# A change to a kernel

A Trainium2 kernel in Tile for eight cores. Each change is traced through the code before it is run; then its result is given, and at the end why.

## The inputs

From the reference program:

~~~python
D_MODEL = 1024
BATCH = 1
SEQ = 1024
DEPTH = 1
D_HEAD = 64
A_WIDTH = D_MODEL // 4
B_HEADS = (D_MODEL // 2) // D_HEAD
B_WIDTH = B_HEADS * D_HEAD
C_WIDTH = D_MODEL // 4
D_MIX = A_WIDTH + B_WIDTH + C_WIDTH
SPLIT_SIZES = (A_WIDTH, A_WIDTH, A_WIDTH,
               B_WIDTH, B_WIDTH, B_WIDTH,
               C_WIDTH, C_WIDTH)
IN_COLS = sum(SPLIT_SIZES)
DILATED_BRANCHES = ((128, 1), (512, 4), (2048, 16))
BLK = 128
NUM_BUCKETS = 32
MAX_DISTANCE = 2048
SHORT_CONV = 3
CONFORMER_CONV = 31
FFN_CONV = 3
D_FF = ((8 * D_MODEL // 3 + 127) // 128) * 128
EPS = 1e-6
NEG = -1e30
kernel_name = 'hybrid_shortconv_dilatedattn_conformer_trunk'
_drawn_inputs = setup_float32
def setup_float32(seed: int = 0) -> dict:
    key = jax.random.key(0)
    ks = jax.random.split(key, 20)
    f32 = jnp.float32
    def nrm(k, shape, scale):
        return jax.random.normal(k, shape, f32) * scale
    return {
        'x': nrm(ks[0], (BATCH, SEQ, D_MODEL), 1.0),
        'norm_mix_g': 1.0 + nrm(ks[1], (DEPTH, D_MODEL), 0.02),
        'w_in': nrm(ks[2], (DEPTH, D_MODEL, IN_COLS), D_MODEL ** -0.5),
        'conv_a_w': nrm(ks[3], (DEPTH, SHORT_CONV, A_WIDTH), SHORT_CONV ** -0.5),
        'conv_c_w': nrm(ks[4], (DEPTH, CONFORMER_CONV, C_WIDTH), CONFORMER_CONV ** -0.5),
        'conv_c_b': nrm(ks[5], (DEPTH, C_WIDTH), 0.02),
        'ln_c_g': 1.0 + nrm(ks[6], (DEPTH, C_WIDTH), 0.02),
        'ln_c_b': nrm(ks[7], (DEPTH, C_WIDTH), 0.02),
        'out_norm_g': 1.0 + nrm(ks[8], (DEPTH, D_MIX), 0.02),
        'w_out': nrm(ks[9], (DEPTH, D_MIX, D_MODEL), D_MIX ** -0.5),
        'norm_ffn_g': 1.0 + nrm(ks[10], (DEPTH, D_MODEL), 0.02),
        'w_up': nrm(ks[11], (DEPTH, D_MODEL, 2 * D_FF), D_MODEL ** -0.5),
        'conv_f_w': nrm(ks[12], (DEPTH, FFN_CONV, 2 * D_FF), FFN_CONV ** -0.5),
        'w_down': nrm(ks[13], (DEPTH, D_FF, D_MODEL), D_FF ** -0.5),
        'rel_bias': nrm(ks[14], (NUM_BUCKETS, B_HEADS), 0.5),
        'final_g': 1.0 + nrm(ks[15], (D_MODEL,), 0.02),
    }
def setup_float32(seed=0):
    import zlib
    import numpy as np
    out = dict(_drawn_inputs(seed))
    spreads = {}
    factors = {'conv_c_b': 3.675,
     'ln_c_g': 5.919,
     'ln_c_b': 7.292,
     'out_norm_g': 3.947,
     'norm_ffn_g': 5.157,
     'final_g': 2.867}
    for name, (base, spread) in spreads.items():
        noise = np.random.default_rng([zlib.crc32(name.encode()), seed]).standard_normal(out[name].shape)
        drawn = base * np.exp(spread * noise) if base else spread * noise
        out[name] = __import__('jax').numpy.asarray(drawn.astype(out[name].dtype))
    for name, factor in factors.items():
        out[name] = (out[name] * factor).astype(out[name].dtype)
    return out
def setup_inputs():
    return {k: jnp.asarray(v).astype(jnp.bfloat16) for k, v in setup_float32(0).items()}
~~~

## The kernel

This version passes the check below. Parts that the changes do not touch are left out, as marked.

~~~python
import math
import ml_dtypes
import numpy as np
import concourse.bass as bass
import concourse.tile as tile
from concourse import mybir
from concourse.libnrt import PhysicalAddress, get_dma_mask_from_physical, logical_to_physical_core_id
BF = mybir.dt.bfloat16
F32 = mybir.dt.float32
AF = mybir.ActivationFunctionType
ALU = mybir.AluOpType
AX = mybir.AxisListType
NEG = -1e30
EPS = 1e-6
S = 1024
D = 1024
DFF = 2816
L1, L3 = 383, 255
def input_shard_spec():
    return {}
def _bucket(dist):
    d = np.maximum(dist, 1).astype(np.float32)
    large = 16 + (np.log(d / np.float32(16)) / np.float32(math.log(128.0)) * np.float32(16)).astype(np.int32)
    large = np.minimum(large, 31)
    return np.where(dist < 16, dist, large)
def _onehots():
    cols = []
    for dil in (1, 4):
        m = np.arange(L1)
        for rel in (255 - m, m - 127):
            cols.append((rel, (rel >= 0) & (rel <= 128), dil))
    m = np.arange(L1)
    m3 = np.arange(L3)
    for rel in (127 - m3, m3 - 127):
        cols.append((rel, (rel >= 0) & (rel % 2 == 0), 8))
    out = []
    for rel, ok, dil in cols:
        b = _bucket(np.maximum(rel, 0) * dil)
        a = np.zeros((33, rel.size), np.float32)
        for c in range(rel.size):
            if ok[c]:
                a[b[c], c] = 1.0
            else:
                a[32, c] = NEG
        out.append(a)
    return out
def _consts():
    ident = np.eye(128, dtype=np.float32)
    p = np.arange(128)
    i32 = (p[:, None] % 32 == np.arange(32)[None]).astype(np.float32)
    i16 = (p[:, None] % 16 == np.arange(16)[None]).astype(np.float32)
    m2 = (p[:, None] // 32 == np.arange(4)[None]).astype(np.float32)
    m3 = (p[:, None] // 16 == np.arange(8)[None]).astype(np.float32)
    return np.concatenate(
        [ident, -ident[::-1], i32, i16, m2, m3], axis=1
    ).astype(ml_dtypes.bfloat16)
def kernel(tc, ins, outs):
# ... lines 58 to 64 left out
    oh = _onehots()[::2]
    oh.append(np.zeros((33, -sum(a.shape[1] for a in oh) % 128), np.float32))
    ohw = sum(a.shape[1] for a in oh)
    oh_t = nc.inline_tensor(np.concatenate(oh, axis=1).astype(ml_dtypes.bfloat16), name="c_oh")
    cst_t = nc.inline_tensor(_consts(), name="c_cst")
    hm = np.ones((8, 128), np.float32)
    hm[0] = 0
    hm_t = nc.inline_tensor(hm, name="c_hm")
    scr = nc.dram_tensor("c_scr", [1, ohw], BF)
    I32 = mybir.dt.int32
    scv = nc.dram_tensor("c_scv", [S, 64], BF)
    pid = nc.sync.partition_id()
    from contextlib import ExitStack
    with ExitStack() as st:
        pool = st.enter_context(tc.sbuf_pool(name="main", bufs=1))
        psum = st.enter_context(tc.psum_pool(name="ps", bufs=6))
        psacc = st.enter_context(tc.psum_pool(name="psacc", bufs=1))
        early_cm = ExitStack()
        early = early_cm.enter_context(tc.sbuf_pool(name="early", bufs=1))
        def PS(shape, dt=F32, name="ps"):
            return psum.tile(shape, dt, name=name, tag="ps")
        MS = mybir.EngineType
        ms1 = ExitStack()
        ms1.enter_context(tc.manual_schedule(engines={MS.PE, MS.Activation, MS.DVE, MS.Pool, MS.SP}))
        rb = pool.tile([33, 1], BF, name="rb")
        nc.vector.memset(rb[32:33, :], 1.0)
        xts = []
        xT = early.tile([128, 8, 32 + S], BF, name="xT")
        vec = early.tile([70, 128], BF, name="vec")
        vecb = early.tile([28, 128], BF, name="vecb")
        cfl = pool.tile([44, 3, 128], BF, name="cf")
        VO = {}
        rows = [0, 0]
        def vrow(eng, which, nm, src, n):
            t = (vec, vecb)[which]
            r = rows[which]
            eng.dma_start(out=t[r : r + n, :], in_=src)
            VO[nm] = (which, r)
            rows[which] += n
        wqkv = early.tile([128, 8, 192], BF, name="wqkv")
        oht = early.tile([33, ohw], BF, name="oht")
        idn = pool.tile([128, 316], BF, name="idn")
        A23 = early.tile([128, 1552], BF, name="A23")
# ... lines 108 to 112 left out
        def load_x(i):
            xt = early.tile([128, D], BF, name="xt", tag="xt", bufs=8)
            nc.sync.dma_start(out=xt[:], in_=x[128 * i : 128 * i + 128, :])
            xts.append(xt)
        load_x(0)
        nc.sync.dma_start(out=idn[:], in_=cst_t[:, :])
# ... lines 119 to 125 left out
        def load_wqkv(j):
            nc.sync.dma_start(
                out=wqkv[:, :, 64 * j : 64 * j + 64],
                in_=w_in[:, :, bass.ds(pid * 64 + 768 + 512 * j, 64)],
            )
# ... lines 131 to 135 left out
        hmask = pool.tile([128, 1], F32, name="hmask")
        nc.sync.dma_start(out=hmask[:], in_=hm_t[bass.ds(pid, 1), :].rearrange("a p -> p a"))
        Rr = early.tile([128, 32 + S], F32, name="Rr")
        ones = pool.tile([128, 4, 128], BF, name="ones")
# ... lines 140 to 143 left out
        one1 = pool.tile([128, 1], F32, name="one1")
# ... lines 145 to 148 left out
        oT = [psacc.tile([128, 512], F32, name=f"oT{i}") for i in range(2)]
        def warm(n):
            wt = PS([128, 512], name="warm")
            for _ in range(n):
                nc.tensor.matmul(wt[:], lhsT=ones[:, 3, :], rhs=ones[:].rearrange("p a b -> p (a b)"), start=True, stop=True, skip_group_check=True)
        w_c = early.tile([128, 8, 512], BF, name="w_c")
        w_a = early.tile([128, 8, 768], BF, name="w_a")
        dg = early.tile([128, 62, 128], BF, name="dg")
        P1 = early.tile([128, 8, 256], BF, name="P1")
        P2a = early.tile([128, 4, 256], BF, name="P2a")
        P2b = early.tile([128, 4, 128], BF, name="P2b")
        P3 = early.tile([128, 8, 128], BF, name="P3")
        PT = [early.tile([128, 8, 128], BF, name=f"PT{i}") for i in range(5)]
        qa = early.tile([65, S], BF, name="qa")
        ka = early.tile([65, S], BF, name="ka")
        Vb = []
        for b in range(3):
            vb = early.tile([128, 8, 128], BF, name=f"V{b}")
# ... lines 167 to 170 left out
        onec = pool.tile([128, 3], BF, name="onec")
# ... lines 172 to 174 left out
        gate = pool.tile([64, 2], BF, name="gate")
        ysend = pool.tile([64, 8, 130], BF, name="ysend")
        yrecv = pool.tile([128, 8, 130], BF, name="yrecv")
        nc.vector.memset(ysend[:, 0, 0:2], 0.0)
        mhalf = pool.tile([128, 4], F32, name="mhalf")
        nc.gpsimd.memset(mhalf[:], -0.5)
        cmat = pool.tile([128, 2, 128], BF, name="cmat")
        nc.gpsimd.memset(cmat[:, 1, :], -1.0 / 256)
        warm(4)
        gfin = pool.tile([128, D], BF, name="gfin")
        wup01 = pool.tile([128, 2, 8, 2, 256], BF, name="wup01", tag="gather")
        wup = []
        def load_wup(t, c):
            for hf in range(2):
                o = hf * DFF + 256 * c
                nc.sync.dma_start(out=t[:, :, hf, :], in_=w_up[:, :, o : o + 256])
            wup.append(t)
        vecT = [pool.tile([128, 70], F32, name="vecT"), pool.tile([128, 28], F32, name="vecTb")]
        def vtrans(which):
            n = rows[which]
            vps = PS([128, n], BF, name="vps")
            nc.tensor.transpose(vps[:], (vec, vecb)[which][0:n, :], ident[0:n, 0:n])
            nc.vector.tensor_copy(vecT[which][:, 0:n], vps[:])
        def V(nm, i=0):
            w, r = VO[nm]
            return vecT[w][:, r + i : r + i + 1]
        ss = pool.tile([128, 8], F32, name="ss")
        rs = pool.tile([128, 8], F32, name="rs")
        rsb = pool.tile([128, 2, 8], BF, name="rsb")
        junk = early.tile([128, D], BF, name="junk")
        junkv = early.tile([128, D], BF, name="junkv")
        id32 = early.tile([128, 128], BF, name="id32")
        def vsq(i):
            nc.vector.scalar_tensor_tensor(
                junkv[:], xts[i][:], 1.0, xts[i][:], op0=ALU.mult, op1=ALU.mult, accum_out=ss[:, i : i + 1]
            )
        def xtile(i):
            tp = PS([128, 8, 128], BF, name="tp")
            for k in range(8):
                nc.tensor.transpose(tp[:, k, :], xts[i][:, 128 * k : 128 * k + 128], ident)
            if i == 1:
                vsq(1)
            else:
                nc.scalar.activation(junk[:], xts[i][:], AF.Square, accum_out=ss[:, i : i + 1])
            nc.vector.tensor_copy(xT[:, :, 32 + 128 * i : 160 + 128 * i], tp[:])
        def rstd(n):
            g = slice(4 * n, 4 * n + 4)
            nc.gpsimd.tensor_scalar(rs[:, g], ss[:, g], D * EPS, None, op0=ALU.add)
            nc.gpsimd.tensor_tensor(rs[:, g], rs[:, g], mhalf[:], op=ALU.pow)
            nc.gpsimd.tensor_copy(rsb[:, 0, g], rs[:, g])
            nc.gpsimd.tensor_tensor(rsb[:, 1, g], rs[:, g], rsb[:, 0, g], op=ALU.subtract)
        def rows_of_rstd(n):
            rp = PS([128, 4, 128], name="rrp")
            for j in range(4):
                for w in range(2):
                    nc.tensor.matmul(
                        rp[:, j, :],
                        lhsT=rsb[:, w, 4 * n + j : 4 * n + j + 1].to_broadcast([128, 128]),
                        rhs=id32[:],
                        start=(w == 0),
                        stop=(w == 1),
                    )
            return Rr[:, 32 + 512 * n : 544 + 512 * n], rp[:].rearrange("p j q -> p (j q)")
        zps = {}
        def zqk(n, lo=0, hi=8):
            xs = slice(32 + 512 * n, 544 + 512 * n)
            if lo == 0:
                zps[n] = PS([128, 512], name="zqk")
            for k in range(lo, hi):
                nc.tensor.matmul(zps[n][:], lhsT=wqkv[:, k, 0:128], rhs=xT[:, k, xs], start=(k == 0), stop=(k == 7))
        def zv(i):
            for k in range(8):
                nc.tensor.matmul(
                    zvp[i // 4][:, i % 4, :], lhsT=xT[:, k, 32 + 128 * i : 160 + 128 * i], rhs=wqkv[:, k, 128:192], start=(k == 0), stop=(k == 7)
                )
        def evac(n):
            sl = slice(512 * n, 512 * n + 512)
            xs = slice(32 + 512 * n, 544 + 512 * n)
            nc.vector.scalar_tensor_tensor(qa[0:64, sl], zps[n][0:64, :], -0.125, Rr[0:64, xs], op0=ALU.mult, op1=ALU.mult)
            nc.vector.tensor_tensor(ka[0:64, sl], zps[n][64:128, :], Rr[64:128, xs], op=ALU.mult)
        xtile(0)
        xtile(1)
        vtrans(0)
        nc.vector.tensor_scalar(cmat[:, 0, :], ident, -1.0 / 256, None, op0=ALU.add)
        nc.vector.tensor_scalar(id32[:], ident, 32.0, None, op0=ALU.mult)
        xtile(2)
        offs = np.cumsum([0] + [a.shape[1] for a in oh])
        nb = ohw // 128
        bp = PS([128, nb], name="bp")
        for b in range(nb):
            nc.tensor.matmul(bp[:, b : b + 1], lhsT=oht[:, 128 * b : 128 * b + 128], rhs=rb[:], start=True, stop=True)
        bvt = early.tile([128, nb], BF, name="bvt")
        nc.vector.tensor_copy(bvt[:], bp[:])
        warm(2)
        xtile(3)
        A2T = early.tile([128, 4, 128], BF, name="A2T")
        A3T = early.tile([128, 8, 128], BF, name="A3T")
        def perm(t, n):
            nc.scalar.copy(
                t[:].rearrange("p r (g s) -> p r g s", g=n),
                ident.rearrange("p (s r) -> p r s", r=n).unsqueeze(2).to_broadcast([128, n, n, 128 // n]),
            )
        perm(A3T, 8)
        dga = 0
        cch = pool.tile([128, 62], F32, name="cch")
        nc.vector.tensor_scalar(cch[:], vecT[0][:, VO["cc"][1] : VO["cc"][1] + 62], 0.5, None, op0=ALU.mult)
        def dgs(n, eng=nc.gpsimd):
            nonlocal dga
            for i in range(dga, dga + n):
                h, j = i // 31, i % 31
                w = cch[:, 2 * j + h : 2 * j + h + 1]
                if eng is nc.scalar:
                    eng.mul(dg[:, 2 * j + h, :], ident, w)
                else:
                    eng.tensor_scalar(dg[:, 2 * j + h, :], ident, V("cc", 2 * j + h), 0.5, op0=ALU.mult, op1=ALU.mult)
            dga += n
        dgs(6)
        rstd(0)
        dgs(6)
        bq = PS([nb, 128], BF, name="bq")
        nc.tensor.transpose(bq[:], bvt[:], ident)
        warm(2)
        bvec = early.tile([nb, 128], BF, name="bvec")
        nc.vector.tensor_copy(bvec[:], bq[:])
        T12 = early.tile([128, 2, 256], BF, name="T12")
        T3 = early.tile([128, 128], BF, name="T3")
# ... lines 301 to 310 left out
        woa = early.tile([128, 2, D], BF, name="woa")
        wob = early.tile([128, 4, D], BF, name="wob")
        woc = early.tile([128, 2, D], BF, name="woc")
# ... lines 314 to 333 left out
        rs32 = pool.tile([128, 8], F32, name="rs32")
# ... lines 335 to 345 left out
        for lo, n, w, src in ((0, 4, 4, i32), (512, 8, 8, i16)):
# ... lines 347 to 350 left out
        zvp = [PS([128, 4, 64], name="zv") for _ in range(2)]
        def vevac(lo, hi):
            nc.vector.tensor_tensor(
                Vb[0][:, lo:hi, 0:64], zvp[lo // 4][:], rs32[:, lo:hi].unsqueeze(2).to_broadcast([128, hi - lo, 64]), op=ALU.mult
            )
# ... lines 356 to 361 left out
        hTo = early.tile([128, 8, 160], BF, name="hTo")
        xTo = pool.tile([128, 8, 130], BF, name="xTo")
        for k in range(8):
            nc.scalar.activation(hTo[:, k, :], xT[:, k, bass.ds(pact, 160)], AF.Copy, scale=V("g_mix", k))
        ro = pool.tile([128, 160], BF, name="ro")
# ... lines 367 to 369 left out
        u = pool.tile([128, 2, 160], BF, name="u")
        def cproj(h, j):
            cp = oT[h][:, 0:320].rearrange("p (j t) -> p j t", j=2)
            for k in range(8):
                c = 256 * j + 128 * h
                nc.tensor.matmul(cp[:, j, :], lhsT=w_c[:, k, c : c + 128], rhs=hTo[:, k, :], start=(k == 0), stop=(k == 7))
        ths = [pool.tile([128, 160], F32, name=f"sig{h}") for h in range(2)]
        def csig(h):
            nc.scalar.activation(ths[h][:], oT[h][:, 160:320], AF.Tanh, scale=0.5)
        def cglu(h):
            nc.vector.scalar_tensor_tensor(u[:, h, :], ths[h][:], 1.0, oT[h][:, 0:160], op0=ALU.add, op1=ALU.mult)
        ah = pool.tile([128, 2, 132], BF, name="ah")
        aps = {}
        def aproj(h, js):
            if js[0] == 0:
                aps[h] = PS([128, 3, 132], name="ap")
            ap = aps[h]
            for j in js:
                c = 256 * j + 128 * h
                for k in range(8):
                    nc.tensor.matmul(ap[:, j, :], lhsT=w_a[:, k, c : c + 128], rhs=hTo[:, k, 28:160], start=(k == 0), stop=(k == 7))
# ... lines 391 to 395 left out
        nm = pool.tile([128, 24], F32, name="nm")
        sm = pool.tile([128, 24], F32, name="sm")
        m2 = nm[:, 8:16].rearrange("p (n r) -> p n r", n=2)
        def score(dst, q, k, bias):
            nc.tensor.matmul(dst, lhsT=q, rhs=k, start=True, stop=False)
            nc.tensor.matmul(dst, lhsT=nflip, rhs=bias, start=False, stop=True)
        def rmin(dst, src):
            nc.vector.tensor_reduce(dst, src, axis=AX.X, op=ALU.min)
        def ex(dst, src, c):
            nc.scalar.activation(dst, src, AF.Exp, bias=nm[:, c : c + 1], scale=-1.0, accum_out=sm[:, c : c + 1])
        def qb(n):
            return q64[:, 128 * n : 128 * n + 128]
        def g1(n):
            sp = PS([128, 2, 256], name="sp")
            for j in range(2):
                score(sp[:, j, :], qb(n + j), k64[:, 128 * (n + j - 1) : 128 * (n + j + 1)], T1)
            rmin(nm[:, n : n + 2], sp[:])
            return sp
        def g1e():
            sp = PS([128, 512], name="sp")
            score(sp[:, 0:256], qb(7), k64[:, 768:1024], T1)
            score(sp[:, 256:384], qb(0), k64[:, 0:128], T1[:, 128:256])
            rmin(nm[:, 7:8], sp[:, 0:256])
            rmin(nm[:, 0:1], sp[:, 256:384])
            return sp
        def g2(rr):
            sp = PS([128, 2, 256], name="sp")
            for j in range(2):
                r = 2 * rr + j
                score(sp[:, j, :], q4[:, r, 128:256], k4[:, r, :], T2)
            rmin(m2[:, 1, 2 * rr : 2 * rr + 2], sp[:])
            for j in range(2):
                r = 2 * rr + j
                ex(P2a[:, r, :], sp[:, j, :], 12 + r)
        def g2e():
            sp = PS([128, 4, 128], name="sp")
            for r in range(4):
                score(sp[:, r, :], q4[:, r, 0:128], k4[:, r, 0:128], T2[:, 128:256])
            rmin(m2[:, 0, :], sp[:])
            for r in range(4):
                ex(P2b[:, r, :], sp[:, r, :], 8 + r)
        def g3(h):
            sp = PS([128, 4, 128], name="sp")
            for j in range(4):
                i = 4 * h + j
                score(sp[:, j, :], q8[:, i, :], k8[:, i, :], T3)
            rmin(nm[:, 16 + 4 * h : 20 + 4 * h], sp[:])
            for j in range(4):
                i = 4 * h + j
                ex(P3[:, i, :], sp[:, j, :], 16 + i)
        uc = pool.tile([128, 2, 130], BF, name="uc")
        cps = []
        def conv(h, lo, hi):
            if lo == 0:
                cps.append(PS([128, 130], name="cvp"))
            for j in range(lo, hi):
                nc.tensor.matmul(cps[h][:], lhsT=dg[:, 2 * j + h, :], rhs=u[:, h, j : j + 130], start=(j == 0), stop=(j == 30))
            if hi == 31:
                nc.vector.tensor_scalar(uc[:, h, :], cps[h][:], V("cb", h), None, op0=ALU.add)
        g2(0)
        g2(1)
        for i in range(4, 8):
            zv(i)
        vevac(4, 8)
        nc.sync.dma_start(out=w_a[:, 0:4, :], in_=w_in[:, 0:4, 0:768])
        nc.sync.dma_start(out=scv[:, :].rearrange("(i p) c -> p i c", p=128), in_=Vb[0][:, :, 0:64])
        nc.sync.dma_start(out=woc[:], in_=w_out[768:1024, :].rearrange("(k p) n -> p k n", p=128))
        nc.sync.dma_start(
            out=Vb[1][:, :, 0:64].rearrange("p (r n) c -> p r n c", r=4),
            in_=bass.AP(scv, 0, [[4 * 64, 128], [64, 4], [512 * 64, 2], [1, 64]]),
        )
        nc.sync.dma_start(out=Vb[2][:, :, 0:64], in_=scv[:, :].rearrange("(p i) c -> p i c", i=8))
        nc.sync.dma_start(out=w_a[:, 4:8, :], in_=w_in[:, 4:8, 0:768])
        nc.sync.dma_start(out=cfl[:], in_=ins["conv_f_w"][0].rearrange("j (m p) -> m j p", p=128))
        for c in range(2):
            load_wup(wup01[:, c], c)
        g2e()
        mpb = PS([128, 128], name="mp")
        mp, bs = mpb[:, 0:16], mpb[:, 16:112]
        X2 = pool.tile([128, 4, 2, 4], BF, name="X2")
        nc.vector.tensor_tensor(
            X2[:],
            m2.rearrange("p n r -> p r n").unsqueeze(3).to_broadcast([128, 4, 2, 4]),
            mk2.unsqueeze(1).unsqueeze(1).to_broadcast([128, 4, 2, 4]),
            op=ALU.mult,
        )
        vtrans(1)
        g3(0)
        g3(1)
        X3 = pool.tile([128, 8, 8], BF, name="X3")
        nc.vector.tensor_tensor(
            X3[:],
            nm[:, 16:24].unsqueeze(2).to_broadcast([128, 8, 8]),
            mk3.unsqueeze(1).to_broadcast([128, 8, 8]),
            op=ALU.mult,
        )
        def wobg(eng, h):
            if eng is nc.scalar:
                eng.mul(wob[:, h, :], wob[:, h, :], V("go", 2 + h))
            else:
                eng.tensor_scalar(wob[:, h, :], wob[:, h, :], V("go", 2 + h), 1.0, op0=ALU.mult, op1=ALU.mult)
        s1s = [g1(1), g1(3)]
        for r in range(4):
            nc.tensor.matmul(mp[:, 0:8], lhsT=A2[:, r, :], rhs=X2[:, r, :, :], start=(r == 0), stop=(r == 3))
        for i in range(8):
            nc.tensor.matmul(mp[:, 8:16], lhsT=A3[:, i, :], rhs=X3[:, i, :], start=(i == 0), stop=(i == 7))
        mj = pool.tile([128, 8], BF, name="mj")
        m01 = pool.tile([128, 8], F32, name="m01")
        nc.vector.tensor_copy(m01[:], mp[:, 0:8])
        nc.vector.tensor_tensor(m01[:], mp[:, 8:16], m01[:], op=ALU.min)
        s1s.append(g1(5))
        s1s.append(g1e())
        cproj(0, 1)
        cproj(0, 0)
        cproj(1, 1)
        csig(0)
        nc.vector.tensor_tensor(mj[:], m01[:], nm[:, 0:8], op=ALU.min)
        nc.vector.tensor_copy(nm[:, 0:8], mj[:])
        cglu(0)
        def ex1(lo, hi):
            for n in range(lo, hi):
                ex(P1[:, n, :], s1s[(n - 1) // 2][:, (n - 1) % 2, :], n)
        ex(P1[:, 0, 128:256], s1s[3][:, 256:384], 0)
        ex1(1, 3)
        for r in range(4):
            nc.tensor.matmul(bs[:, 8 * r : 8 * r + 8], lhsT=A2T[:, r, :], rhs=mj[:], start=True, stop=True)
        for i in range(8):
            nc.tensor.matmul(bs[:, 32 + 8 * i : 40 + 8 * i], lhsT=A3T[:, i, :], rhs=mj[:], start=True, stop=True)
        cproj(1, 0)
        wt = pool.tile([128, 24], F32, name="wt")
        bx = pool.tile([128, 96], F32, name="bx")
        nc.vector.tensor_tensor(
            bx[:, 0:32].rearrange("p (t g) -> p t g", g=4),
            bs[:, 0:32].rearrange("p (t g) -> p t g", g=4),
            mk2.unsqueeze(1).to_broadcast([128, 8, 4]),
            op=ALU.mult,
        )
# ... lines 533 to 548 left out
        first = [True, True]
        def pv(bank, dst, v, p, last=False):
            nc.tensor.matmul(dst, lhsT=v, rhs=p, start=first[bank], stop=last, skip_group_check=True)
            first[bank] = False
        o4 = [t[:].rearrange("p (s r) -> p r s", r=4) for t in oT]
        o8 = [t[:].rearrange("p (s r) -> p r s", r=8) for t in oT]
        def wscale(t, c):
            nc.vector.tensor_scalar(t, t, wt[:, c : c + 1], None, op0=ALU.mult)
        def tr(g, blocks, eng):
            tp = PS([128, 8, 128], BF, name="ptp")
            for i, b in enumerate(blocks):
                nc.tensor.transpose(tp[:, i, :], b, ident)
            n = len(blocks)
            (nc.vector.tensor_copy if eng else nc.scalar.copy)(PT[g][:, 0:n, :], tp[:, 0:n, :])
        b1 = [(n, j) for n in range(8) for j in range(2) if n + j]
        def pv1(g, bl):
            for i, (n, j) in enumerate(bl):
                pv(n // 4, oT[n // 4][:, 128 * (n % 4) : 128 * (n % 4) + 128], Vb[0][:, n - 1 + j, :], PT[g][:, i, :])
# ... lines 567 to 573 left out
        sw = pool.tile([128, 16], F32, name="sw")
        nc.vector.tensor_tensor(sw[:], sm[:, 8:24], wt[:, 8:24], op=ALU.mult)
        Y2 = pool.tile([128, 4, 2, 4], BF, name="Y2")
# ... lines 577 to 582 left out
        Y3 = pool.tile([128, 8, 8], BF, name="Y3")
# ... lines 584 to 596 left out
        den = pool.tile([128, 8], F32, name="den")
        rdb = pool.tile([128, 8], BF, name="rden")
# ... lines 599 to 604 left out
        rrow = early.tile([64, 2, 512], BF, name="rrow")
        def rsp(bk):
            rps = PS([64, 4, 128], name="rps")
            for j in range(4):
                n = 4 * bk + j
                nc.tensor.matmul(rps[:, j, :], lhsT=rdb[:, n : n + 1].to_broadcast([128, 64]), rhs=ident, start=True, stop=True)
            nc.scalar.copy(rrow[:, bk, :], rps[:].rearrange("p j t -> p (j t)"))
# ... lines 612 to 619 left out
        def pv3(bk):
            for i in range(8):
                pv(bk, o8[bk][:, i, :], Vb[2][:, i, :], PT[4][:, i, 64 * bk : 64 * bk + 64], last=(i == 7))
        def ysnd(bk):
            nc.vector.tensor_tensor(
                ysend[:, 4 * bk : 4 * bk + 4, 2:130],
                oT[bk][0:64, :].rearrange("p (s t) -> p s t", s=4),
                rrow[:, bk, :].rearrange("p (s t) -> p s t", s=4),
                op=ALU.mult,
            )
# ... lines 630 to 638 left out
        goch = pool.tile([128, 2], F32, name="goch")
        lbh = pool.tile([128, 2], F32, name="lbh")
# ... lines 641 to 648 left out
        dga3 = early.tile([128, 6, 128], BF, name="dga3")
# ... lines 650 to 653 left out
        mid = pool.tile([2, 2], BF, name="mid")
        nc.vector.tensor_scalar(mid[:], ident[0:2, 0:2], hmask[0:2, :], None, op0=ALU.mult)
        ya = pool.tile([128, 2, 130], BF, name="ya")
        yaf = pool.tile([128, 2, 130], F32, name="yaf")
        ag = [pool.tile([128, 2, 132], F32, name=f"ag{h}") for h in range(2)]
        def yag(h):
            nc.scalar.copy(ag[h][:], aps[h][:, 0:2, :])
        def yah(h):
            nc.vector.tensor_tensor(ah[:, h, :], aps[h][:, 2, :], ag[h][:, 0, :], op=ALU.mult)
        def taps(h):
            for j in range(3):
                nc.tensor.matmul(aps[h][:, 0, 0:130], lhsT=dga3[:, 2 * j + h, :], rhs=ah[:, h, j : j + 130], start=(j == 0), stop=(j == 2))
        def yaf_(h):
            nc.vector.tensor_tensor(yaf[:, h, :], aps[h][:, 0, 0:130], ag[h][:, 1, 2:132], op=ALU.mult)
        def row_rstd(nm, sq, n, col, po, halo=None):
# ... lines 669 to 673 left out
            r_ = pool.tile([128, 2], BF, name=nm + "r")
            sb_ = pool.tile([128, 2], F32, name=nm + "b")
# ... lines 676 to 681 left out
        def cpath():
# ... lines 683 to 686 left out
            sq2 = pool.tile([128, 2, 130], BF, name="sq2")
            nc.scalar.activation(sq2[:], cen[:], AF.Square)
            dc = pool.tile([128, 2, 130], F32, name="dc")
# ... lines 690 to 697 left out
            du = pool.tile([128, 2, 130], F32, name="du")
            nc.vector.tensor_tensor(du[:], dc[:], rc.unsqueeze(1).to_broadcast([128, 2, 130]), op=ALU.mult)
            ec = pool.tile([128, 2, 130], F32, name="ec")
            dl = pool.tile([128, 2, 130], F32, name="dl")
# ... lines 702 to 705 left out
            yield
            nc.vector.scalar_tensor_tensor(du[:], ec[:], 1.0, dl[:], op0=ALU.add, op1=ALU.mult)
            sqc = pool.tile([128, 2, 130], BF, name="sqc")
            nc.scalar.activation(sqc[:], du[:], AF.Square)
            yield
            r = row_rstd("rd", lambda h, sl: sqc[:, h, sl], 2, 2, misc[1][:, 0:256])
# ... lines 712 to 718 left out
        yc = pool.tile([128, 2, 130], BF, name="yc")
# ... lines 720 to 725 left out
        misc = [psacc.tile([128, 512], F32, name=f"oT{i}") for i in range(2)]
        def mslices(m0):
            nm = min(3, 8 - m0)
            return nm, slice(m0, m0 + nm), [slice(128 * m, 128 * m + 128) for m in range(m0, m0 + nm)]
        x2T = [pool.tile([128, min(3, 8 - m0), 130], BF, name=f"x2T{m0}") for m0 in (0, 3, 6)]
        sqf = [pool.tile([128, min(3, 8 - m0), 130], BF, name=f"sqf{m0}") for m0 in (0, 3, 6)]
        xg = [pool.tile([128, 130], BF, name=f"xg{k}") for k in range(8)]
        sqb = pool.tile([128, 4, 130], BF, name="sqb")
        sq3 = pool.tile([128, 2, 130], BF, name="sq3")
        cfT = pool.tile([128, 3, 44], F32, name="cfT")
        def outb(g):
            nm, mt, mc = mslices(3 * g)
            for j in range(nm):
                for h in range(4):
                    nc.tensor.matmul(ops[g][:, j, :], lhsT=wob[:, h, mc[j]], rhs=yrecv[:, 2 * h, :], start=(j == 0 and h == 0), stop=False, skip_group_check=True)
        rbg = row_rstd("rb", lambda h, sl: sqb[:, h, sl], 4, 1, misc[0][:, 0:256])
        ra = row_rstd("ra", lambda h, sl: sq3[:, h, sl], 2, 0, misc[0][:, 256:512])
        def outc(g):
            nm, mt, mc = mslices(3 * g)
            for j in range(nm):
                for h in range(2):
                    nc.tensor.matmul(ops[g][:, j, :], lhsT=woc[:, h, mc[j]], rhs=yc[:, h, :], start=False, stop=False, skip_group_check=True)
        aproj(0, [0])
        nc.vector.tensor_copy(yrecv[64:128, 0:8:2, :], yrecv[0:64, 1:8:2, :])
        next(cgen)
        nc.scalar.activation(sqb[:], yrecv[:, 0:8:2, :], AF.Square)
        aproj(0, [1])
        next(cgen)
        aproj(0, [2])
        yag(0)
        yah(0)
        next(rbg)
        next(rbg)
        aproj(1, [0])
        next(cgen)
        aproj(1, [1])
        rb_ = next(rbg)
        nc.vector.tensor_tensor(yrecv[:, 0:8:2, :], yrecv[:, 0:8:2, :], rb_.unsqueeze(1).to_broadcast([128, 4, 130]), op=ALU.mult)
        aproj(1, [2])
        yag(1)
        ops = [PS([128, min(3, 8 - m0), 130], name="op") for m0 in (0, 3, 6)]
        taps(0)
        next(cgen)
        yah(1)
        yaf_(0)
        outb(0)
        taps(1)
        yaf_(1)
        next(cgen)
        nc.scalar.activation(sq3[:], yaf[:], AF.Square)
        outb(1)
        next(ra)
        next(ra)
        next(cgen)
        outb(2)
        cfps = PS([128, 3, 64], BF, name="cfps")
        for j in range(3):
            nc.tensor.transpose(cfps[:, j, 0:44], cfl[:, j, :], ident[0:44, 0:44])
# ... lines 784 to 788 left out
        def outa(g):
            nm, mt, mc = mslices(3 * g)
            for j in range(nm):
                for h in range(2):
                    nc.tensor.matmul(ops[g][:, j, :], lhsT=woa[:, h, mc[j]], rhs=ya[:, h, :], start=False, stop=(h == 1), skip_group_check=True)
            nc.vector.tensor_tensor(x2T[g][:], ops[g][:], xTo[:, mt, :], op=ALU.add)
        def xgs(eng, k):
            if eng is nc.scalar:
                eng.mul(xg[k][:], x2T[k // 3][:, k % 3, :], V("gf", k))
            else:
                eng.tensor_scalar(xg[k][:], x2T[k // 3][:, k % 3, :], V("gf", k), None, op0=ALU.mult)
        def sqs(eng, g):
            eng.tensor_tensor(sqf[g][:], x2T[g][:], x2T[g][:], op=ALU.mult)
        outa(0)
        xgs(nc.scalar, 0)
        xgs(nc.scalar, 1)
        xgs(nc.vector, 2)
        sqs(nc.gpsimd, 0)
        outc(2)
        outa(1)
# ... lines 809 to 814 left out
        for g in (1, 2):
            sqs(nc.vector, g)
        early_cm.close()
        late = st.enter_context(tc.sbuf_pool(name="late", bufs=1, reuse_waits="tile"))
        wdn = []
        def load_wdn(c):
            t = late.tile([128, 2, D], BF, name=f"wdn{c}")
            nc.sync.dma_start(out=t[:], in_=w_down[:, 2 * c : 2 * c + 2, :])
            wdn.append(t)
        wup2 = pool.tile([128, 8, 2, 256], BF, name="wup2")
        nc.sync.dma_start(out=wup2[:, :, 0, :], in_=w_up[:, :, 512:768])
        nc.sync.dma_start(out=gate[:], in_=ysend[:, 4, 2:4])
        nc.sync.dma_start(out=wup2[:, :, 1, :], in_=w_up[:, :, DFF + 512 : DFF + 768])
        wup.append(wup2)
        for c in range(3, 11):
            t = late.tile([128, 8, 2, 256], BF, name=f"wup{c}")
# ... lines 831 to 833 left out
        for c in range(7, 11):
            load_wdn(c)
        nc.sync.dma_start(out=gfin[:], in_=ins["final_g"][:].unsqueeze(0).to_broadcast([128, D]))
        rfs = pool.tile([128, 130], F32, name="rfs_sb")
        gT = late.tile([128, 22, 128], BF, name="gT")
        wk = st.enter_context(tc.sbuf_pool(name="wk", bufs=4))
        def upmm(m, src, ups=None, ks=range(8)):
            up = PS([128, 2, 130], name="up") if ups is None else ups
            for j in range(2):
                for k in ks:
                    nc.tensor.matmul(
                        up[:, j, :],
                        lhsT=wup[m // 2][:, k, j, 128 * (m % 2) : 128 * (m % 2) + 128],
                        rhs=src(k),
                        start=(k == 0 and j == 0),
                        stop=(k == 7),
                        skip_group_check=True,
                    )
            return up
        NE = 5
        xgk = lambda k: xg[k][:]
        early_up = [upmm(m, xgk, None, [0]) for m in range(3)]
        for k in (1, 2):
            for m in range(3):
                upmm(m, xgk, early_up[m], [k])
        upmm(0, xgk, early_up[0], range(3, 6))
        rfg = row_rstd("rf", lambda h, sl: sqf[h // 3][:, h % 3, sl], 8, 2, misc[0][:, 0:256], halo=mid[:])
        next(rfg)
        next(rfg)
        for m in range(1, 3):
            upmm(m, xgk, early_up[m], range(3, 6))
        for m in range(2):
            upmm(m, xgk, early_up[m], range(6, 8))
        rf = next(rfg)
        nc.scalar.copy(rfs[:], rf)
        nc.scalar.activation(onec[:, 0:1], ones[:, 3, 0:1], AF.Silu)
        upmm(2, xgk, early_up[2], range(6, 8))
        early_up += [upmm(m, xgk) for m in range(3, NE)]
        h2 = [pool.tile([128, 130], BF, name=f"h2T{k}") for k in range(8)]
        for k in range(8):
            nc.vector.tensor_tensor(h2[k][:], xg[k][:], rf, op=ALU.mult)
        h2k = lambda k: h2[k][:]
        dn = [psacc.tile([128, 512], F32, name=f"oT{i}") for i in range(2)]
        def down(m, hs=(0, 1)):
            for h in hs:
                nc.tensor.matmul(
                    dn[h][:],
                    lhsT=gT[:, m, :],
                    rhs=wdn[m // 2][:, m % 2, 512 * h : 512 * h + 512],
                    start=False,
                    stop=(m == 21),
                    skip_group_check=True,
                )
        def glu(m, a, b):
            sg = wk.tile([128, 128], F32, name="sg", tag="sg")
            nc.scalar.activation(sg[:], a[:], AF.Silu)
            nc.gpsimd.tensor_tensor(gT[:, m, :], sg[:], b[:], op=ALU.mult)
        LAG = 7
        upn = []
        for m in range(22):
            if m < NE:
                for e in range(2 if m == 0 else m + 1, min(m + 2, NE)) if m else range(2):
                    un = wk.tile([128, 2, 130], F32, name="upn", tag="upn", bufs=3)
                    nc.vector.tensor_tensor(un[:], early_up[e][:], rfs[:].unsqueeze(1).to_broadcast([128, 2, 130]), op=ALU.mult)
                    upn.append(un)
                up = upn[m]
            else:
                up = upmm(m, h2k)
            if m == NE:
                for h in range(2):
                    for k in range(4):
                        nc.tensor.matmul(
                            dn[h][:, 128 * k : 128 * k + 128],
                            lhsT=x2T[(4 * h + k) // 3][:, (4 * h + k) % 3, 2:130],
                            rhs=ident,
                            start=(k == 0),
                            stop=False,
                            skip_group_check=True,
                        )
            cv = []
            for j in range(2):
                t = wk.tile([128, 128], F32, name=f"t{j}", tag=f"t{j}")
                nc.scalar.activation(t[:], up[:, j, 2:130], AF.Copy, scale=cfT[:, 2, 22 * j + m : 22 * j + m + 1])
                cv.append(t)
            for q in (1, 0):
                for j, t in enumerate(cv):
                    ci = 22 * j + m
                    nc.vector.scalar_tensor_tensor(
                        t[:], up[:, j, q : q + 128], cfT[:, q, ci : ci + 1], t[:], op0=ALU.mult, op1=ALU.add
                    )
            if m:
                glu(m - 1, *prev)
            prev = cv
            if m >= LAG:
                down(m - LAG)
        glu(21, *prev)
        nc.scalar.activation(onec[:, 1:2], ones[:, 3, 0:1], AF.Sqrt)
        for m in range(22 - LAG, 19):
            down(m)
        for h in range(2):
            for m in (19, 20, 21):
                down(m, (h,))
        ms1.close()
        fs = pool.tile([128, 4], F32, name="fs")
        jk = late.tile([128, 512], BF, name="jk")
        for h in range(2):
            nc.scalar.activation(jk[:], dn[h][:], AF.Square, accum_out=fs[:, h : h + 1])
            if h == 0:
                nc.gpsimd.tensor_scalar(fs[:, 2:3], fs[:, 0:1], 1.0 / D, EPS, op0=ALU.mult, op1=ALU.add)
        nc.scalar.activation(fs[:, 3:4], fs[:, 1:2], AF.Sqrt, scale=1.0 / D, bias=fs[:, 2:3])
        nc.vector.reciprocal(fs[:, 3:4], fs[:, 3:4])
        NP = 4
        W = D // NP
        hs = [slice(W * h, W * h + W) for h in range(NP)]
        obs = []
        for h in range(NP):
            ob = late.tile([128, W], BF, name=f"ob{h}")
            o = (W * h) % 512
            nc.vector.scalar_tensor_tensor(ob[:], dn[W * h // 512][:, o : o + W], fs[:, 3:4], gfin[:, hs[h]], op0=ALU.mult, op1=ALU.mult)
            obs.append(ob)
        oall = pool.tile([128, 8, D], BF, name="oall", tag="gather")
        with tc.collective(replica_groups=groups, shared_outs=[oall[:]], sems=NP) as cc:
            for arm in tc.SwitchCoreId([mybir.EngineType.Pool], n=128):
                rank = arm.logical % 8
                phys = [logical_to_physical_core_id(arm.logical - rank + r, arm.node_id_4, trn_type="TRN2") for r in range(8)]
                if rank:
                    to = PhysicalAddress.from_phys(phys[0], node_id=arm.node_id_4)
                    for h in range(NP):
                        cc.remote_dma(
                            oall[:, rank, hs[h]],
                            obs[h][:],
                            remote_sem=cc.sems[h],
                            pid=to.pnc,
                            routing_id=to.rid,
                            dma_engine_mask=get_dma_mask_from_physical(phys[rank], phys[0]),
                        )
                else:
                    cc.wait_entry_barrier(synchronizes=[oall[:]])
                    n = sum(bin(get_dma_mask_from_physical(phys[r], phys[0])).count("1") for r in range(1, 8))
                    for h in range(NP):
                        cc.wait_inc(cc.sems[h], n, acquire=[oall[:, :, hs[h]]])
        with tc.If(pid == 0):
            for h in range(NP):
                nc.sync.dma_start(out=out[0, 0:128, hs[h]], in_=obs[h][:])
            for h in range(NP):
                nc.sync.dma_start(
                    out=out[0, 128:1024, hs[h]].rearrange("(r p) f -> p r f", p=128), in_=oall[:, 1:8, hs[h]]
                )
~~~

## The check

Each version is built for the chip and then run in the instruction-level simulator with its race detector on. The run must end, and the outputs must be finite and agree with the reference within bounds. A version can fail by a data race, a semaphore race, a deadlock, NaN or inf, wrong values, a read of memory that it has not written, or a refusal by the build. The simulator fills memory that was never written with NaN and refuses most reads of bytes that still belong to an earlier tile. Tile gives a tile its slot at its first write; tiles of one tag take their slots in the order in which the code first writes them, while other ready work may be reordered; a deadlock over slots is found when the kernel is built.

## Change 1, to the kernel above

~~~diff
--- before.py
+++ after.py
@@ -77,12 +77,12 @@
     from contextlib import ExitStack
     with ExitStack() as st:
         pool = st.enter_context(tc.sbuf_pool(name="main", bufs=1))
-        psum = st.enter_context(tc.psum_pool(name="ps", bufs=6))
+        psum = st.enter_context(tc.psum_pool(name="ps", bufs=5))
         psacc = st.enter_context(tc.psum_pool(name="psacc", bufs=1))
         early_cm = ExitStack()
         early = early_cm.enter_context(tc.sbuf_pool(name="early", bufs=1))
-        def PS(shape, dt=F32, name="ps"):
-            return psum.tile(shape, dt, name=name, tag="ps")
+        def PS(shape, dt=F32, name="ps", tag="ps"):
+            return psum.tile(shape, dt, name=name, tag=tag, bufs=5 if tag == "ps" else 1)
         MS = mybir.EngineType
         ms1 = ExitStack()
         ms1.enter_context(tc.manual_schedule(engines={MS.PE, MS.Activation, MS.DVE, MS.Pool, MS.SP}))
@@ -239,7 +239,7 @@
         def zqk(n, lo=0, hi=8):
             xs = slice(32 + 512 * n, 544 + 512 * n)
             if lo == 0:
-                zps[n] = PS([128, 512], name="zqk")
+                zps[n] = PS([128, 512], name="zqk", tag="px")
             for k in range(lo, hi):
                 nc.tensor.matmul(zps[n][:], lhsT=wqkv[:, k, 0:128], rhs=xT[:, k, xs], start=(k == 0), stop=(k == 7))
         def zv(i):
@@ -447,7 +447,7 @@
         cps = []
         def conv(h, lo, hi):
             if lo == 0:
-                cps.append(PS([128, 130], name="cvp"))
+                cps.append(PS([128, 130], name="cvp", tag="px" if h else "ps"))
             for j in range(lo, hi):
                 nc.tensor.matmul(cps[h][:], lhsT=dg[:, 2 * j + h, :], rhs=u[:, h, j : j + 130], start=(j == 0), stop=(j == 30))
             if hi == 31:
@@ -470,7 +470,7 @@
         for c in range(2):
             load_wup(wup01[:, c], c)
         g2e()
-        mpb = PS([128, 128], name="mp")
+        mpb = PS([128, 128], name="mp", tag="px")
         mp, bs = mpb[:, 0:16], mpb[:, 16:112]
         X2 = pool.tile([128, 4, 2, 4], BF, name="X2")
         nc.vector.tensor_tensor(
@@ -763,7 +763,7 @@
         nc.vector.tensor_tensor(yrecv[:, 0:8:2, :], yrecv[:, 0:8:2, :], rb_.unsqueeze(1).to_broadcast([128, 4, 130]), op=ALU.mult)
         aproj(1, [2])
         yag(1)
-        ops = [PS([128, min(3, 8 - m0), 130], name="op") for m0 in (0, 3, 6)]
+        ops = [PS([128, min(3, 8 - m0), 130], name="op", tag="ps" if m0 else "px") for m0 in (0, 3, 6)]
         taps(0)
         next(cgen)
         yah(1)
@@ -870,16 +870,24 @@
         upmm(2, xgk, early_up[2], range(6, 8))
         early_up += [upmm(m, xgk) for m in range(3, NE)]
         h2 = [pool.tile([128, 130], BF, name=f"h2T{k}") for k in range(8)]
+        upn = []
+        def scale_up(e):
+            un = wk.tile([128, 2, 130], F32, name="upn", tag="upn", bufs=3)
+            nc.vector.tensor_tensor(un[:], early_up[e][:], rfs[:].unsqueeze(1).to_broadcast([128, 2, 130]), op=ALU.mult)
+            upn.append(un)
+        scale_up(0)
         for k in range(8):
             nc.vector.tensor_tensor(h2[k][:], xg[k][:], rf, op=ALU.mult)
         h2k = lambda k: h2[k][:]
-        dn = [psacc.tile([128, 512], F32, name=f"oT{i}") for i in range(2)]
-        def down(m, hs=(0, 1)):
+        dn = [psacc.tile([128, 512], F32, name=f"oT{i}") for i in range(2)] + [psum.tile([128, 512], F32, name="dn2", tag="px", bufs=1)]
+        dcol = [(0, 512), (512, 768), (768, 1024)]
+        def down(m, hs=(0, 1, 2)):
             for h in hs:
+                lo, hi = dcol[h]
                 nc.tensor.matmul(
-                    dn[h][:],
+                    dn[h][:, 0 : hi - lo],
                     lhsT=gT[:, m, :],
-                    rhs=wdn[m // 2][:, m % 2, 512 * h : 512 * h + 512],
+                    rhs=wdn[m // 2][:, m % 2, lo:hi],
                     start=False,
                     stop=(m == 21),
                     skip_group_check=True,
@@ -889,24 +897,21 @@
             nc.scalar.activation(sg[:], a[:], AF.Silu)
             nc.gpsimd.tensor_tensor(gT[:, m, :], sg[:], b[:], op=ALU.mult)
         LAG = 7
-        upn = []
         for m in range(22):
             if m < NE:
-                for e in range(2 if m == 0 else m + 1, min(m + 2, NE)) if m else range(2):
-                    un = wk.tile([128, 2, 130], F32, name="upn", tag="upn", bufs=3)
-                    nc.vector.tensor_tensor(un[:], early_up[e][:], rfs[:].unsqueeze(1).to_broadcast([128, 2, 130]), op=ALU.mult)
-                    upn.append(un)
+                for e in range(m + 1, min(m + 2, NE)):
+                    scale_up(e)
                 up = upn[m]
             else:
                 up = upmm(m, h2k)
             if m == NE:
-                for h in range(2):
-                    for k in range(4):
+                for h, (lo, hi) in enumerate(dcol):
+                    for k in range(lo // 128, hi // 128):
                         nc.tensor.matmul(
-                            dn[h][:, 128 * k : 128 * k + 128],
-                            lhsT=x2T[(4 * h + k) // 3][:, (4 * h + k) % 3, 2:130],
+                            dn[h][:, 128 * k - lo : 128 * k - lo + 128],
+                            lhsT=x2T[k // 3][:, k % 3, 2:130],
                             rhs=ident,
-                            start=(k == 0),
+                            start=(128 * k == lo),
                             stop=False,
                             skip_group_check=True,
                         )
@@ -930,27 +935,32 @@
         nc.scalar.activation(onec[:, 1:2], ones[:, 3, 0:1], AF.Sqrt)
         for m in range(22 - LAG, 19):
             down(m)
-        for h in range(2):
+        for h in range(3):
             for m in (19, 20, 21):
                 down(m, (h,))
-        ms1.close()
-        fs = pool.tile([128, 4], F32, name="fs")
+        fs = pool.tile([128, 8], F32, name="fs")
         jk = late.tile([128, 512], BF, name="jk")
-        for h in range(2):
-            nc.scalar.activation(jk[:], dn[h][:], AF.Square, accum_out=fs[:, h : h + 1])
+        dgn = late.tile([128, 768], F32, name="dgn")
+        for h, (lo, hi) in enumerate(dcol):
+            nc.scalar.activation(jk[:, 0 : hi - lo], dn[h][:, 0 : hi - lo], AF.Square, accum_out=fs[:, h : h + 1])
             if h == 0:
-                nc.gpsimd.tensor_scalar(fs[:, 2:3], fs[:, 0:1], 1.0 / D, EPS, op0=ALU.mult, op1=ALU.add)
-        nc.scalar.activation(fs[:, 3:4], fs[:, 1:2], AF.Sqrt, scale=1.0 / D, bias=fs[:, 2:3])
-        nc.vector.reciprocal(fs[:, 3:4], fs[:, 3:4])
+                nc.gpsimd.tensor_scalar(fs[:, 3:4], fs[:, 0:1], 1.0 / D, EPS, op0=ALU.mult, op1=ALU.add)
+            elif h == 1:
+                nc.gpsimd.tensor_scalar(fs[:, 4:5], fs[:, 1:2], 1.0 / D, fs[:, 3:4], op0=ALU.mult, op1=ALU.add)
+            if h < 2:
+                nc.vector.tensor_tensor(dgn[:, lo:hi], dn[h][:, 0 : hi - lo], gfin[:, lo:hi], op=ALU.mult)
+        nc.scalar.activation(fs[:, 5:6], fs[:, 2:3], AF.Sqrt, scale=1.0 / D, bias=fs[:, 4:5])
+        nc.vector.reciprocal(fs[:, 6:7], fs[:, 5:6])
         NP = 4
         W = D // NP
         hs = [slice(W * h, W * h + W) for h in range(NP)]
-        obs = []
-        for h in range(NP):
-            ob = late.tile([128, W], BF, name=f"ob{h}")
-            o = (W * h) % 512
-            nc.vector.scalar_tensor_tensor(ob[:], dn[W * h // 512][:, o : o + W], fs[:, 3:4], gfin[:, hs[h]], op0=ALU.mult, op1=ALU.mult)
-            obs.append(ob)
+        obs = [late.tile([128, W], BF, name=f"ob{h}") for h in range(NP)]
+        rn = fs[:, 6:7]
+        nc.vector.tensor_scalar(obs[0][:], dgn[:, hs[0]], rn, None, op0=ALU.mult)
+        nc.scalar.mul(obs[1][:], dgn[:, hs[1]], rn)
+        nc.vector.tensor_scalar(obs[2][:], dgn[:, hs[2]], rn, None, op0=ALU.mult)
+        nc.vector.scalar_tensor_tensor(obs[3][:], dn[2][:, 0:256], rn, gfin[:, hs[3]], op0=ALU.mult, op1=ALU.mult)
+        ms1.close()
         oall = pool.tile([128, 8, D], BF, name="oall", tag="gather")
         with tc.collective(replica_groups=groups, shared_outs=[oall[:]], sems=NP) as cc:
             for arm in tc.SwitchCoreId([mybir.EngineType.Pool], n=128):
~~~

### Trace

1. Hunks in order.
 - H1: pool `ps` goes from 6 to 5 slots. `PS` gains `tag`; tag `px` has one slot.
 - H2: `zqk` tiles move to `px`.
 - H3: `cvp` for h=1 moves to `px`.
 - H4: `mpb` moves to `px`.
 - H5: `ops[0]` moves to `px`; `ops[1]` and `ops[2]` stay in `ps`.
 - H6: `scale_up` is added and `scale_up(0)` runs before `h2`. `dn` gets a third tile `dn2` in `px`. `dcol` splits the columns 512/256/256.
 - H7: the `upn` loop calls `scale_up`, and the seeding of `dn` follows `dcol`.
 - H8: the tail has three parts, a new `dgn` of 768 fp32, `fs` with 8 columns, `obs` written on DVE and ACT, and `ms1.close()` after them.

2. Bank count. `ps` takes 5, `px` 1, and `oT0` and `oT1` 2, which makes 8. Eight banks of 2 KiB exist per partition, and no tile exceeds 512 fp32. `dn2` at [128, 512] fp32 is exactly one bank. Space in PSUM closes at 8 of 8.

3. The `px` chain, by first write, is `zqk(0)`, `zqk(1)`, `mpb`, `cvp(1)`, `op0`, `dn2`. Each needs every access of its predecessor to be able to finish without the successor. The links follow one at a time.

4. `zqk(0)` to `zqk(1)`. The slot frees after `evac(0)`, whose DVE instructions read `zps[0]` and `Rr`. `Rr` comes from `rows_of_rstd(0)`, a PE product. Could the PE queue hold `zqk(1)` before `rows_of_rstd(0)`? The calls are in the left-out lines, so this link cannot be decided from the printed code and is not guessed.

5. `zqk(1)` to `mpb`. The first write of `mpb` is `nc.tensor.matmul(mp[:, 0:8], lhsT=A2[:, r, :]...)`, after `g2`, `g2e`, `g3` and `g1(1)`, `g1(3)`. Those score with q and k views covering all of `qa` and `ka`, for example `qb(n + j)` up to block 4 and the strided `q4`, so `evac(1)` is ahead of them in the data flow. This link holds.

6. `mpb` to `cvp(1)`. The printed readers of `mpb` are `m01` (DVE, `mp`) and `bx[:, 0:32]` (DVE, `bs`). The remaining `bs` read and the calls of `conv(1, ...)` are in left-out lines. The printed part shows no PE work on `mpb` that would have to follow `conv(1, 0, ...)`. `cps[h]` still indexes by append order, because only the tag changed.

7. `cvp(1)` to `op0`. `cvp(1)` is last read by `nc.vector.tensor_scalar(uc[:, h, :], cps[h][:], ...)` at `hi == 31`. `op0` is first written by `outb(0)`, after several `next(cgen)` steps. Nothing printed makes that DVE read depend on `op0`. `outb(0)` uses `start=(j == 0 and h == 0)`, so the bank's written bits are cleared on entry; this holds whatever `cvp(1)` left.

8. `op0` to `dn2`. `op0` is last read by the `x2T[0]` add in `outa(0)`. `dn2` is first written at m = 5 in the seeding, which reads `x2T` anyway. This link closes on that DVE add.

9. `ps` with 5 slots, score phase. `s1s` holds four tiles until their exponentials. Live tiles run g3(0), g3(1), g1(1), g1(3), g1(5): five. `g1e` needs g3(0) freed, whose `ex` calls use only `rmin` results, with no PE work behind `g1e`. The `ex1` calls need `mj`, which needs the `mp` products; these stand in PE order before any later `ps` tile, and `mpb` no longer takes a `ps` slot. No circle shows here.

10. `ps`, output phase. `aps[0]`, `aps[1]`, `op1`, `op2` make four. `cfps` is a fifth. Any centring tile inside `cpath` is in left-out lines; the `aps` tiles free at `yaf_(0)` and `yaf_(1)`, both before `outb(1)`. Two tiles leave `ps` here (`op0`, and `cvp(1)` earlier), against one slot removed.

11. `ps`, up-projection. `early_up[0..4]` fill all five slots. `upmm(5)` waits for `early_up[0]`, whose only reader is `scale_up(0)` on DVE. That waits for `nc.scalar.copy(rfs[:], rf)`, and `rf` is made on PE before `upmm(3)`. So m = 5 unblocks. At m = 12, `up` waits for tile 7, read by DVE and ACT at m = 7; `down(5)` follows in PE order and is not needed for it. At m = 21 the wait is for tile 16, likewise done.

12. `upn` with 3 slots. Tiles 0 and 1 come before or at m = 0, tile 2 at m = 1, tile 3 at m = 2, which needs tile 0's readers of m = 0, earlier on both ACT and DVE. At m = 4, `range(5, 5)` is empty and `upn[4]` came at m = 3. `upn`, `wk`, `rfs` and `early_up` are all bound before `scale_up(0)`. The count is five tiles, as before.

13. Seeding. h = 0: k 0..3, columns 0..511. h = 1: lo 512, k 4, 5, columns 0..255, start at k = 4. h = 2: lo 768, k 6, 7, start at 128·6 = 768. One start per bank, first there. The Trainium skill's PSUM page says such a start clears bits over the whole bank and later columns then overwrite; the later k does that. `down` writes `0 : hi - lo` with `wdn` columns `lo:hi`, widths 512, 256, 256. Each of the three gets m = 0..14 in the loop, 15..18, then 19..21 with stop at 21. All 22 terms reach each part.

14. Tail arithmetic. fs[3] = ss0/D + EPS; fs[4] = ss1/D + fs[3]; fs[5] = sqrt(ss2/D + fs[4]); fs[6] is its reciprocal. That equals the full mean over 1024 columns. `obs[0..2]` take `dgn` 0:256, 256:512, 512:768; `dgn` is written 0:512 from `dn[0]` and 512:768 from `dn[1]`. `obs[3]` reads `dn[2][:, 0:256]`, columns 768:1024, with `gfin[:, hs[3]]`. No column is missed, and every read has a writer before it.

15. Operands. Pool reads only `fs` in SBUF, with an immediate and a [128, 1] fp32 scalar. DVE takes one PSUM input, `dn`, with `gfin` in SBUF. ACT reading `dn[0]` for Square and DVE reading it for `dgn` share a bank, and two readers on one bank collide per the Trainium skill. Both accesses are in Tile on one tensor, and Tile serializes same-bank pairs of two engines. A race does not follow.

16. Moving `ms1.close()` leaves the tail in code order. ACT: three Squares, Sqrt, mul. Pool: fs[3], fs[4]. DVE: `dgn` twice, reciprocal, three `obs`. Each waits only on earlier lines, so no circle arises. The `px` and `oT` banks have no later owner.

17. Space. `late` grows by 3072 bytes, `fs` by 16. The printed `late` tiles come to 45056 + 65536 + 5632 + 1024 + 2048 + 3072 = 122368, `wk` about 9264, and printed `main` about 61 KB. This total, of `main`, `late` and `wk` without `early`, is near 193 KB against about 213 KB usable; left-out small tiles would not plausibly fill the gap.

18. Weighing. No printed line yields a fault. The riskiest new access is the single `px` slot passed from `zqk(0)` to `zqk(1)` and from `mpb` to `cvp(1)`; part of that order is unseen, and a deadlock found by the build would be the failure there. The printed links close on `evac`, `uc`, `outa(0)` and the seeding order. The forecast is that the version passes.

Verdict before the run: it passes the check (chance of passing: 75 in 100).

### Result

The version passed the check.

## Why change 1 passed

A near version deadlocked:

~~~text
concourse.bass_interp.DeadlockException: Deadlock detected!
Tile sp_653 (needed by I-654, InstMatmult from kernel.py::404) is waiting for a slot of tag 'px' of pool 'ps' (bufs=1); all of that tag's slots are held by mp_589.
If the tiles on a line above must be live at the same time, raise bufs= for their tag or give some of them another tag.
Core 0, ins I-655, InstMatmult from kernel.py::405 deadlocked waiting for instruction I-654, InstMatmult from kernel.py::404 to start in instruction I-655
Core 0, ins I-656, InstMatmult from kernel.py::404 deadlocked waiting for instruction I-655, InstMatmult from kernel.py::405 to start in instruction I-656
[cut]
~~~

From that version to this one:

~~~diff
--- before.py
+++ after.py
@@ -82,10 +82,6 @@
         early_cm = ExitStack()
         early = early_cm.enter_context(tc.sbuf_pool(name="early", bufs=1))
-        psn = [0, False]
-        def PS(shape, dt=F32, name="ps"):
-            psn[0] += 1
-            if psn[0] % 6 or psn[1]:
-                return psum.tile(shape, dt, name=name, tag="ps")
-            return psum.tile(shape, dt, name=name, tag="px", bufs=1)
+        def PS(shape, dt=F32, name="ps", tag="ps"):
+            return psum.tile(shape, dt, name=name, tag=tag, bufs=5 if tag == "ps" else 1)
         MS = mybir.EngineType
         ms1 = ExitStack()
@@ -244,5 +240,5 @@
             xs = slice(32 + 512 * n, 544 + 512 * n)
             if lo == 0:
-                zps[n] = PS([128, 512], name="zqk")
+                zps[n] = PS([128, 512], name="zqk", tag="px")
             for k in range(lo, hi):
                 nc.tensor.matmul(zps[n][:], lhsT=wqkv[:, k, 0:128], rhs=xT[:, k, xs], start=(k == 0), stop=(k == 7))
@@ -452,5 +448,5 @@
         def conv(h, lo, hi):
             if lo == 0:
-                cps.append(PS([128, 130], name="cvp"))
+                cps.append(PS([128, 130], name="cvp", tag="px" if h else "ps"))
             for j in range(lo, hi):
                 nc.tensor.matmul(cps[h][:], lhsT=dg[:, 2 * j + h, :], rhs=u[:, h, j : j + 130], start=(j == 0), stop=(j == 30))
@@ -475,5 +471,5 @@
             load_wup(wup01[:, c], c)
         g2e()
-        mpb = PS([128, 128], name="mp")
+        mpb = PS([128, 128], name="mp", tag="px")
         mp, bs = mpb[:, 0:16], mpb[:, 16:112]
         X2 = pool.tile([128, 4, 2, 4], BF, name="X2")
@@ -768,5 +764,5 @@
         aproj(1, [2])
         yag(1)
-        ops = [PS([128, min(3, 8 - m0), 130], name="op") for m0 in (0, 3, 6)]
+        ops = [PS([128, min(3, 8 - m0), 130], name="op", tag="ps" if m0 else "px") for m0 in (0, 3, 6)]
         taps(0)
         next(cgen)
@@ -855,5 +851,4 @@
                     )
             return up
-        psn[1] = True
         NE = 5
         xgk = lambda k: xg[k][:]
~~~

The riskiest place is the single-slot tag `px`: each tile in it must be finished before the next one's first write. In this version the order is `zqk(0)`, `zqk(1)`, `mpb`, `cvp(1)`, `op0`, `dn2`, fixed by explicit tags such as `mpb = PS([128, 128], name="mp", tag="px")`. No score tile carries `px`, because `sp = PS(...)` keeps the default `tag="ps"`.

The near version put every sixth `PS` call into `px` by `psn[0] % 6`. There `mp_589` and a later score tile, `sp_653`, both fell in `px`. The message says `sp_653` waits for the slot that `mp_589` holds. `mpb` stays live at least until `bs[:, 32 + 8 * i : 40 + 8 * i]` is written by PE and `bs` is read (the printed read, into `bx[:, 0:32]`, is on DVE). Those matmuls need `mj`, and stand behind the `g1` scores in the manually scheduled PE order. So the score waits for `mpb`, and `mpb` waits for PE work queued behind the score. The message names the tiles, not the call, but the count gives it: the `PS` calls after `mpb` are `vtrans(1)`, `g3(0)`, `g3(1)`, `g1(1)`, `g1(3)` and `g1(5)`, so the sixth, which falls in `px` again, is the tile of `g1(5)`.

The rule that a slot is free only after the old tile's last access is Tile's: a tile's release depends on all its accessors. The message itself shows only that `mp_589` still held the slot.

On a chip. No chip run of this version is shown, and a pass in the simulator leaves that open.

The trace in hindsight. The forecast was right. Step 6 decided it, finding in the printed part no PE work on `mpb` that would have to follow the next `px` tile, `cvp(1)`; step 9 added that `mpb` no longer takes a `ps` slot. Two notes:
- Step 9 says that `mj` needs the `mp` products and leaves out that `mj` also reads `nm[:, 0:8]`, which holds the minima of all four `g1` tiles; so those four must be live together, and they fit in five slots.
- Step 17 says "about 9264" for `wk`: before padding, sg, t0 and t1 take 4·512 each, 6144, and `upn` 3·1040, 3120, so about 9264 stands.

Steps 4, 6 and 10 rest on left-out lines; the pass settles their slot order in the build and simulator. Step 17's total stayed partly estimated.

To carry over. When PSUM tiles move to a one-slot tag under a manual engine order, list that tag's tiles in first-write order and check that no later one is written on PE before work that the earlier one still needs.
